# A change to a kernel

A Trainium2 kernel in raw Bass. Each change is traced through the code before it is run; then its result is given, and at the end why.

## The inputs

From the reference program:

~~~python
D_MODEL = 1024
BATCH = 1
SEQ = 1024
DEPTH = 1
CHUNK = 64
HG_HEADS = 4
HG_DK = 128
HG_DV = 128
HG_QK_W = HG_HEADS * HG_DK
HG_V_W = HG_HEADS * HG_DV
ATT_HEADS = 8
ATT_KV_HEADS = 2
ATT_GROUP = ATT_HEADS // ATT_KV_HEADS
ATT_DH = 64
ATT_Q_W = ATT_HEADS * ATT_DH
ATT_KV_W = ATT_KV_HEADS * ATT_DH
WINDOW = 128
WINDOW_CHUNKS = WINDOW // CHUNK
MIX_W = HG_V_W + ATT_Q_W
IN_WIDTHS = (HG_QK_W, HG_QK_W, HG_V_W, HG_V_W, ATT_Q_W, ATT_KV_W, ATT_KV_W)
IN_DIM = sum(IN_WIDTHS)
IN_SPLITS = tuple(sum(IN_WIDTHS[:i + 1]) for i in range(len(IN_WIDTHS) - 1))
N_BUCKETS = 32
MAX_DISTANCE = 128
N_GROUPS = 4
EXPERTS_PER_GROUP = 8
N_EXPERTS = N_GROUPS * EXPERTS_PER_GROUP
TOP_K = 2
D_EXPERT = 512
EXPERT_BLOCK = 256
ALPHA = (2.0 * DEPTH) ** 0.25
BETA = (8.0 * DEPTH) ** -0.25
EPS = 1e-5
kernel_name = "hybrid_hgrn2_swa_sink_hmoe_block"
_drawn_inputs = setup_inputs
def setup_inputs(seed: int = 0) -> dict:
    key = jax.random.key(seed)
    ks = jax.random.split(key, 24)
    L, D = DEPTH, D_MODEL
    def nrm(k, shape, scale):
        return jax.random.normal(k, shape, jnp.float32) * scale
    col_scale = jnp.concatenate([
        jnp.ones((2 * HG_QK_W,), jnp.float32), jnp.full((HG_V_W,), BETA, jnp.float32),
        jnp.ones((HG_V_W + ATT_Q_W + ATT_KV_W,), jnp.float32), jnp.full((ATT_KV_W,), BETA, jnp.float32)])
    return {
        "x": nrm(ks[0], (BATCH, SEQ, D), 1.0),
        "c": nrm(ks[1], (BATCH, D), 1.0),
        "w_in": nrm(ks[2], (L, D, IN_DIM), D ** -0.5) * col_scale,
        "b_in": nrm(ks[3], (L, IN_DIM), 0.02),
        "w_out": nrm(ks[4], (L, MIX_W, D), MIX_W ** -0.5) * BETA,
        "hg_lower": nrm(ks[5], (L + 1, HG_QK_W), 1.0),
        "hg_norm": 1.0 + nrm(ks[6], (L, HG_DV), 0.02),
        "attn_sinks": nrm(ks[7], (L, ATT_HEADS), 0.5),
        "rel_bias": nrm(ks[8], (N_BUCKETS, ATT_HEADS), 0.5),
        "ada_w": nrm(ks[9], (L, D, 6 * D), 0.5 * D ** -0.5),
        "ada_b": nrm(ks[10], (L, 6 * D), 0.02),
        "ln1_g": 1.0 + nrm(ks[11], (L, D), 0.02),
        "ln1_b": nrm(ks[12], (L, D), 0.02),
        "ln2_g": 1.0 + nrm(ks[13], (L, D), 0.02),
        "ln2_b": nrm(ks[14], (L, D), 0.02),
        "w_group": nrm(ks[15], (L, D, N_GROUPS), D ** -0.5),
        "b_group": nrm(ks[16], (L, N_GROUPS), 0.01),
        "w_sub": nrm(ks[17], (L, D, N_EXPERTS), D ** -0.5),
        "b_sub": nrm(ks[18], (L, N_EXPERTS), 0.01),
        "w1": nrm(ks[19], (L, N_EXPERTS, D, D_EXPERT), D ** -0.5),
        "w3": nrm(ks[20], (L, N_EXPERTS, D, D_EXPERT), D ** -0.5) * BETA,
        "w2": nrm(ks[21], (L, N_EXPERTS, D_EXPERT, D), D_EXPERT ** -0.5) * BETA,
    }
def setup_inputs(seed=0):
    import zlib
    import numpy as np
    out = dict(_drawn_inputs(seed))
    spreads = {}
    factors = {'b_in': 8.0,
     'hg_lower': 8.0,
     'hg_norm': 38.069,
     'attn_sinks': 64.0,
     'rel_bias': 8.0,
     'ada_b': 7.154,
     'ln1_g': 7.925,
     'ln1_b': 8.016,
     'ln2_g': 7.618,
     'ln2_b': 7.876,
     'b_group': 64.0,
     'b_sub': 64.0,
     'w_group': 5.041,
     'w_sub': 5.306,
     'w1': 4.964,
     'w3': 4.593,
     'w2': 4.613}
    for name, (base, spread) in spreads.items():
        noise = np.random.default_rng([zlib.crc32(name.encode()), seed]).standard_normal(out[name].shape)
        drawn = base * np.exp(spread * noise) if base else spread * noise
        out[name] = __import__('jax').numpy.asarray(drawn.astype(out[name].dtype))
    for name, factor in factors.items():
        out[name] = (out[name] * factor).astype(out[name].dtype)
    return out
~~~

## The kernel

This version passes the check below. Parts that the changes do not touch are left out, as marked.

~~~python
from contextlib import ExitStack
import numpy as np
import concourse.bass as bass
from concourse import mybir
P = 128
D = 1024
T = 1024
KD = D // P
NT = T // P
CHUNK = 64
HEADS = 4
HALF = 512
UNITS = HEADS * 2
LEVELS = [32, 16, 8, 4, 2, 1]
AH = 8
KVH = 2
GRP = 4
DH = 64
BAND = 192
DIFFS = 320
NG = 4
EPG = 8
DE = 512
BLK = 64
NE = 32
MAX_BLOCKS = 2 * T // BLK + NE
MAX_EXPERT = T // BLK
ALPHA = 2.0 ** 0.25
EPS = 1e-5
NEG = -1.0e30
SLOT = 4096
OUTS = [((1, 1024, 1024), "float32")]
def block_kernel(nc, x, c, w_in, b_in_row, b_in_cols, w_out, hg_lower_cols, hg_norm, attn_sinks, rel_bias,
# ... lines 34 to 36 left out
    ALU, ACT, AX = mybir.AluOpType, mybir.ActivationFunctionType, mybir.AxisListType
    ctx = ExitStack()
    with ctx:
        def sb(name, shape, dt=f32):
            return ctx.enter_context(nc.sbuf_tensor(name, shape, dt))
        def sem(name):
            return ctx.enter_context(nc.semaphore(name))
# ... lines 44 to 49 left out
        mean = sb("mean", [P, P])
        keep = sb("keep", [P, HALF], mybir.dt.bfloat16)
        modc = sb("modc", [P, 6, KD])
        adac = sb("adac", [P, 6, KD])
        cond = sb("cond", [P, KD])
        small = sb("small", [P, 1024])
        def slot(s):
            return ring[:, s * SLOT:(s + 1) * SLOT]
        mixT = ring[:, 4 * SLOT:6 * SLOT].rearrange("p (m t) -> p m t", m=8)
        hT = hx[:, :].rearrange("p (k t) -> p k t", k=KD)
        x2 = hx[:, :].rearrange("p (t d) -> p t d", t=NT)
        ident, tri = cf[:, 0:128], cf[:, 128:256]
        iota = cf[:, 2 * P:2 * P + MAX_BLOCKS]
        thresholds = cf[:, 2 * P + MAX_BLOCKS:2 * P + MAX_BLOCKS + MAX_EXPERT]
        token_id = cf[:, 2 * P + MAX_BLOCKS + MAX_EXPERT:]
        cut = [0]
        def part(n):
            cut[0] += n
            assert cut[0] <= 17792, cut[0]
            return area[:, cut[0] - n:cut[0]]
# ... lines 70 to 75 left out
        hg0 = cut[0]
        sg, fbuf, bcum, kbuf, score, qdec, kdec = (part(HALF) for _ in range(7))
        qbuf = [part(HALF) for _ in range(2)]
        ebuf = [part(HALF) for _ in range(2)]
        xbuf = [part(HALF) for _ in range(2)]
        state = part(8 * P).rearrange("p (c v) -> p c v", c=8)
        kdT, sq, rms = sa_all[0][:, 0:HALF], sa_all[1][:, 0:HALF], pto
        cut[0] = hg0
        xin = [part(D) for _ in range(2)] + [ring[:, 4 * SLOT + t * D:4 * SLOT + (t + 1) * D] for t in range(NT - 2)]
        xn = [part(D) for _ in range(2)]
        acc = [part(HALF) for _ in range(2)]
        adarow = part(2048)
        trep = area[:, 0:AH * DIFFS].rearrange("p (h m) -> p h m", h=AH)
        wide_masks = area[:, 3072:3072 + 7 * P].bitcast(i32)
        relb = kT
        cond_wide = area[:, 4096:4096 + KD * P].rearrange("p (k m) -> p k m", k=KD)
        hirow = part(HALF)
        onehot = sa_all[1][:, 0:DIFFS]
        rowbuf = pto
        cut[0] = 0
        gt1 = part(D)
        g1, b1 = part(D), part(D)
        xr = [part(D) for _ in range(2)]
        rbuf = [part(D) for _ in range(2)]
        h2T = [part(D) for _ in range(2)]
        wr = part(KD * 36).rearrange("p (k n) -> p k n", k=KD)
        br = part(36)
        lg = part(NT * 36).rearrange("p (t n) -> p t n", t=NT)
        oh = part(2 * NT * NE).rearrange("p (c t e) -> p c t e", c=2, t=NT)
        ohsum = part(NT * NE).rearrange("p (t e) -> p t e", t=NT)
        before = part(9 * NE).rearrange("p (t e) -> p t e", t=9)
        pos = part(NT * NE).rearrange("p (t e) -> p t e", t=NT)
        prod = part(2 * NT * NE)
        counted = part(NE * MAX_EXPERT).rearrange("p (e m) -> p e m", e=NE)
        blkcmp = part(MAX_BLOCKS * NE).rearrange("p (b e) -> p b e", b=MAX_BLOCKS)
        row_oh = part(2 * NT * BLK).rearrange("p (n r) -> p n r", r=BLK)
        blk_oh = part(2 * NT * MAX_BLOCKS).rearrange("p (n j) -> p n j", j=MAX_BLOCKS)
        cnt, nblk, bend, bstart, cend, shift, padding = (part(NE) for _ in range(7))
        row0f = part(MAX_BLOCKS)
        cut[0] = 0
        xg, xT, sl, hid, hidT, yo, gt2 = part(D), part(HALF), part(DE), part(DE), part(2 * P), part(HALF), part(HALF)
        g2 = part(D)
        b2 = xg
        late = [part(SLOT) for _ in range(3)]
        ya = [ring[:, t * D:(t + 1) * D] for t in range(NT)]
        yb = [ring[:, (NT + t) * D:(NT + t + 1) * D] for t in range(NT)]
        at = [0]
        def bit(*shape):
            n = int(np.prod(shape))
            at[0] += n
            assert at[0] <= 1024
            v = small[:, at[0] - n:at[0]]
            if len(shape) == 2:
                v = v.rearrange("p (a b) -> p a b", a=shape[0])
            return v
        stats = bit(2, 12)
        mv = bit(2, 2)
        rstd = bit(2, 1)
        lowc = bit(2, HEADS)
        lowd = bit(HEADS)
        lb, oml = bit(HEADS), bit(HEADS)
        bcols = bit(22)
        nbcols = bit(22)
        norm, eps = bit(1), bit(1)
        rel_src = bit(AH)
        carry = bit(P)
        sink = bit(AH)
        mx = bit(2, GRP)
        sums, esink, rden = bit(2, GRP), bit(2, GRP), bit(2, GRP)
        eblast = bit(8)
        ecols, mods = bit(1, KD), bit(2, KD)
        gmax, emax = bit(NT, 8), bit(NT, 8)
# ... lines 148 to 150 left out
        gexp = bit(NT, NG)
        psel, ex, den, wa, wb = bit(NT), bit(NT), bit(NT), bit(NT), bit(NT)
        eid = bit(2, NT)
        eidx = bit(2, NT)
# ... lines 155 to 167 left out
        ps = ctx.enter_context(nc.psum_tensor("ps", [P, 8 * 512], f32))
        def bank(b, n=1):
            return ps[:, b * 512:(b + n) * 512]
        diffs_d = nc.dram_tensor("diffs_d", [P, AH, DIFFS], f32).ap()
        gates_d = nc.dram_tensor("gates_d", [2, D], f32).ap()
        n2_d = nc.dram_tensor("n2_d", [T, D], f32).ap()
        y_d = nc.dram_tensor("y_d", [2 * T + BLK, D], f32).ap()
# ... lines 175 to 183 left out
        v_done, v_evac = sem("v_done"), sem("v_evac")
        z_done, z_act, z_dve, z_sig, q_dec = (sem(n) for n in ("z_done", "z_act", "z_dve", "z_sig", "q_dec"))
        var_ready, rstd_ready, rms_ready = sem("var_ready"), sem("rstd_ready"), sem("rms_ready")
        o_scaled = sem("o_scaled")
        h_ready, xv_evac = sem("h_ready"), sem("xv_evac")
        row_ready, sa_clear = sem("row_ready"), sem("sa_clear")
        s_done, s_shift, p_exp, p_ready, pt_done, pt_evac, o_done, o_evac, sa_read = (sem(n) for n in (
            "s_done", "s_shift", "p_exp", "p_ready", "pt_done", "pt_evac", "o_done", "o_evac", "sa_read"))
        f_ready, lf_ready, scanned, e_in, e_out, x_ready, gram_done, gram_read = (sem(n) for n in (
            "f_ready", "lf_ready", "scanned", "e_in", "e_out", "x_ready", "gram_done", "gram_read"))
        dec_out, kd_in, kd_out, kd_ready, kdt_done, kdt_evac, u_done, st_ready, ho_done, sq_ready, ms_done, head_out = (
            sem(n) for n in ("dec_out", "kd_in", "kd_out", "kd_ready", "kdt_done", "kdt_evac", "u_done", "st_ready",
                             "ho_done", "sq_ready", "ms_done", "head_out"))
        mix_done, mix_read, xr_in, r_in, n2_ready, n2_out, t2_done, t2_evac, rt_done, rt_read = (
            sem("mix_done"), sem("mix_read"), [sem("xr_in0"), sem("xr_in1")], sem("r_in"), sem("n2_ready"),
            [sem("n2_out0"), sem("n2_out1")], sem("t2_done"), sem("t2_evac"), sem("rt_done"), sem("rt_read"))
        pads_ready = sem("pads_ready")
        rexp_in, rexp_out, onehots, ranked, slots_ready, table_done, table_ready, plan_ready, rows_ready = (sem(n) for n in (
            "rexp_in", "rexp_out", "onehots", "ranked", "slots_ready", "table_done", "table_ready", "plan_ready", "rows_ready"))
        w1_in, w3_in, w2_in = ([sem(f"{n}_in{b}") for b in range(3)] for n in ("w1", "w3", "w2"))
        pick_ready = sem("pick_ready")
        xg_in, xg_t, xT_evac = sem("xg_in"), sem("xg_t"), sem("xT_evac")
        gu_done = [sem("gu_done0"), sem("gu_done1")]
        hid_ready, ht_evac = [sem("hid_ready0"), sem("hid_ready1")], [sem("ht_evac0"), sem("ht_evac1")]
        silu_out, ht_done, y_done, y_scaled, y_out = (sem(n) for n in ("silu_out", "ht_done", "y_done", "y_scaled", "y_out"))
        blocks_out, ys_in = sem("blocks_out"), [sem(f"ys_in{t}") for t in range(NT)]
        fin_rows, x2_scaled = sem("fin_rows"), sem("x2_scaled")
        nmr_ready, applied, gained, fin_ready, fin_out = (sem(n) for n in ("nmr_ready", "applied", "gained", "fin_ready", "fin_out"))
        v_chain, a_chain, p_chain = sem("v_chain"), sem("a_chain"), sem("p_chain")
        held = {0: ["ada0", "kv", "wo0"], 1: ["ada1", "aq", "hq"], 2: ["ada2", "hi", "hg"],
                3: ["ada3", "ada4", "ada6", "ada8", "ada10", "hf", "wo1"], 4: ["ada5", "ada7", "ada9", "ada11"]}
        place = {n: (s, i + 1) for s, names in held.items() for i, n in enumerate(names)}
        W_COL = {"hq": 0, "hf": 512, "hi": 1024, "hg": 1536, "aq": 2048, "kv": 2560}
        Z0 = 10
        Z_ALL = Z0 + 3 * UNITS
        SETS = 3
        W1, W3, W2 = [slot(1), slot(3), late[0]], [slot(2), slot(4), late[1]], [slot(0), slot(5), late[2]]
        def arrived(eng, name):
            s, n = place[name]
            eng.wait_ge(piece_in[s], 16 * n)
        def view(name, n=512):
            return slot(place[name][0])[:, 0:KD * n].rearrange("p (k f) -> p k f", k=KD)
        def halves(buf, w):
            v = buf.rearrange("p (n two w) -> p n two w", two=2, w=w)
            return v[:, :, 0, :], v[:, :, 1, :]
        w_in_v = w_in[0].rearrange("(p k) n -> p k n", p=P)
        ada_v = ada_w[0].rearrange("(p k) n -> p k n", p=P)
        block = ctx.enter_context(nc.Block())
        @block.sync
        def _(sp):
            def load(name, src, dst):
                s, n = place[name]
                sp.dma_start(dst, src).then_inc(piece_in[s], 16)
            def load_ada(n):
                load(f"ada{n}", ada_v[:, :, n * 512:(n + 1) * 512], view(f"ada{n}"))
            def load_z(name, n=512):
                load(name, w_in_v[:, :, W_COL[name]:W_COL[name] + n], view(name, n))
# ... lines 241 to 271 left out
            def load_gate_up(b, e):
                sp.dma_start(W1[b], w1[0][e].rearrange("o (p k) f -> (o p) (k f)", p=P)).then_inc(w1_in[b], 16)
                sp.dma_start(W3[b], w3[0][e].rearrange("o (p k) f -> (o p) (k f)", p=P)).then_inc(w3_in[b], 16)
            def load_down(b, e):
                sp.dma_start(W2[b].rearrange("p (k f) -> p k f", k=4),
                             w2[0][e].rearrange("o (k p) f -> (o p) k f", p=P)).then_inc(w2_in[b], 16)
            sp.wait_ge(z_done, Z_ALL)
            load_gate_up(0, slice(0, 1))
            sp.wait_ge(mix_done, NT)
            load_down(0, slice(0, 1))
            load_gate_up(1, slice(1, 2))
            load_down(1, slice(1, 2))
            sp.wait_ge(rows_ready, 1)
            for b in range(2):
                sp.wait_ge(n2_out[b], 16 * NT // 2)
            load_gate_up(2, slice(2, 3))
            sp.wait_ge(w1_in[2], 16)
            load_down(2, slice(2, 3))
            def load_expert(b, e, turn):
                last = sp.value_load(bendi[0:1, bass.ds(e - SETS, 1)], min_val=1, max_val=MAX_BLOCKS)
                sp.wait_ge(w3_in[b - 1], turn * 16 + (16 if b else 0))
                sp.wait_ge(gu_done[1], last)
                load_gate_up(b, bass.ds(e, 1))
                sp.wait_ge(w1_in[b], turn * 16 + 16)
                sp.wait_ge(y_done, last)
                load_down(b, bass.ds(e, 1))
# ... lines 298 to 303 left out
        def _(pool):
# ... lines 305 to 322 left out
            def gather():
                nc.gpsimd.indirect_dma_start(
                    out=xg[0:BLK, :], out_offset=None, in_=n2_d,
                    in_offset=bass.IndirectOffsetOnAxis(ap=pick[0:BLK, 0:1], axis=0)).then_inc(xg_in, 16)
# ... lines 327 to 341 left out
            for t in range(NT):
                for ch, buf in enumerate((ya, yb)):
                    nc.gpsimd.indirect_dma_start(
                        out=buf[t], out_offset=None, in_=y_d,
                        in_offset=bass.IndirectOffsetOnAxis(ap=yrowi[:, ch, t:t + 1], axis=0)).then_inc(ys_in[t], 16)
            pool.wait_ge(fin_rows, 16 * 4)
            for t in range(NT):
                pool.wait_ge(gained, t + 1)
                nc.gpsimd.tensor_tensor(ya[t], ya[t], b2, ALU.add).then_inc(fin_ready, 1)
        @block.scalar
        def _(act):
            n_link = [0]
            def link(ins):
                n_link[0] += 1
                ins.then_inc(a_chain, 1)
                act.wait_ge(a_chain, n_link[0])
            n_norm = [0]
            def root(s):
                n_norm[0] += 1
                act.wait_ge(var_ready, n_norm[0])
                link(nc.scalar.activation(rstd[:, s, :], mv[:, s, 1:2], ACT.Ln, bias=eps))
                nc.scalar.activation(rstd[:, s, :], rstd[:, s, :], ACT.Exp, scale=-0.5).then_inc(rstd_ready, 1)
            def evac_x(t):
                act.wait_ge(xt_done, t + 1)
                nc.scalar.activation(hT[:, 0:4, t * P:(t + 1) * P],
                                     bank(4 + 2 * (t % 2)).rearrange("p (k t) -> p k t", k=4), ACT.Copy).then_inc(xt_evac, 1)
            def sigmoid(z, col, dst, sem_out):
                act.wait_ge(z_done, z + 1)
                nc.scalar.activation(dst, bank(z % 2), ACT.Exp, bias=nbcols[:, col:col + 1], scale=-1.0).then_inc(z_act, 1)
                act.wait_ge(z_act, z + 1)
                link(nc.scalar.activation(dst, dst, ACT.Ln, bias=ones[:, 0:1]))
                nc.scalar.activation(dst, dst, ACT.Exp, scale=-1.0).then_inc(sem_out, 1)
# ... lines 374 to 383 left out
            act.dma_start(sink, attn_sinks.broadcast_to([P, AH])).then_inc(rows_in, 16)
            act.dma_start(hirow, b_in_row[:, 0:HALF].broadcast_to([P, HALF])).then_inc(rows_in, 16)
            act.dma_start(carry, b_in_row[:, HALF:640].broadcast_to([P, P])).then_inc(rows_in, 16)
            act.dma_start(rel_src[0:32], rel_bias).then_inc(rows_in, 16)
            for i, kind in enumerate((2, 5)):
# ... lines 389 to 415 left out
            def attn_exp(n):
                act.wait_ge(s_shift, n + 1)
                lo = CHUNK if n < 2 else 0
                v = sa_all[n % 2][:, 64:].rearrange("p (h k) -> p h k", h=GRP)[:, :, lo:]
                nc.scalar.activation(v, v, ACT.Exp)
                nc.scalar.activation(esink[:, n % 2, :], esink[:, n % 2, :], ACT.Exp).then_inc(p_exp, 1)
            def attn_evac(n):
                i, g = n // 2, n % 2
                act.wait_ge(pt_done, n + 1)
                last = nc.scalar.activation(pto, bank(4), ACT.Copy)
                if i:
                    last = nc.scalar.activation(ptp[CHUNK:P, :], bank(5)[CHUNK:P, 0:GRP * CHUNK], ACT.Copy)
                last.then_inc(pt_evac, 1)
            def attn_out(n):
                i, g = n // 2, n % 2
                act.wait_ge(o_done, n + 1)
                nc.scalar.activation(mixT[g * DH:(g + 1) * DH, 4:8, i * P:(i + 1) * P],
                                     bank(4)[g * DH:(g + 1) * DH, :].rearrange("p (j t) -> p j t", j=GRP),
                                     ACT.Copy).then_inc(o_evac, 1)
            def exp_level(u, lv):
                act.wait_ge(e_in, 6 * u + lv + 1)
                nc.scalar.activation(ebuf[lv % 2], ebuf[lv % 2], ACT.Exp).then_inc(e_out, 1)
            def gate_z(n):
                period, which = n // 3, n % 3
                h, half = period // 2, period % 2
                dst = (sg, qbuf[period % 2], mixT[:, h, half * HALF:(half + 1) * HALF])[which]
                if which == 0 and period:
                    act.wait_ge(f_ready, period)
                if which == 1 and period >= 2:
                    act.wait_ge(gram_read, 7 * (period - 1))
                sigmoid(Z0 + n, (4, 0, 12)[which] + h, dst, z_sig)
# ... lines 447 to 456 left out
            def rms_root(u):
                act.wait_ge(ms_done, u + 1)
                link(nc.scalar.activation(rms, bank(7), ACT.Ln, bias=eps))
                nc.scalar.activation(rms, rms, ACT.Exp, scale=-0.5).then_inc(rms_ready, 1)
# ... lines 461 to 505 left out
            for t in range(NT):
# ... lines 507 to 518 left out
                last.then_inc(t2_evac, 1)
                nc.scalar.activation(x2[:, t, :], x2[:, t, :], ACT.Copy, scale=ALPHA).then_inc(x2_scaled, 1)
            act.wait_ge(rexp_in, 1)
            nc.scalar.activation(gexp, gexp, ACT.Exp).then_inc(rexp_out, 1)
# ... lines 523 to 525 left out
            for half in range(2):
                act.dma_start(gt2[half * BLK:(half + 1) * BLK, :],
                              gates_d[1:2, half * HALF:(half + 1) * HALF].broadcast_to([BLK, HALF])).then_inc(fin_rows, 16)
            act.wait_ge(fin_rows, 16 * 3)
            act.dma_start(y_d[2 * T:2 * T + BLK, :].rearrange("r (h c) -> (r h) c", h=2), gt2).then_inc(y_out, 16)
            def evac_block(count):
                act.wait_ge(xg_t, count)
                for k in range(KD):
                    last = nc.scalar.activation(xT[:, k * BLK:(k + 1) * BLK], bank(0)[:, k * BLK:(k + 1) * BLK],
                                                ACT.Identity, bias=modc[:, 3, k:k + 1], scale=modc[:, 4, k:k + 1])
                last.then_inc(xT_evac, 1)
# ... lines 537 to 561 left out
            for t in range(NT):
                act.wait_ge(fin_ready, t + 1)
                act.dma_start(out[0, t * P:(t + 1) * P, :], ya[t]).then_inc(fin_out, 16)
            act.wait_ge(fin_out, 16 * NT)
        @block.vector
        def _(dve):
            n_link = [0]
            def link(ins):
                n_link[0] += 1
                ins.then_inc(v_chain, 1)
                dve.wait_ge(v_chain, n_link[0])
            V = nc.vector
            n_norm = [0]
            def normalise(src, dst, s, done=None):
                V.bn_stats(stats[:, s, 0:6], src[:, 0:512])
                link(V.bn_stats(stats[:, s, 6:12], src[:, 512:1024]))
                V.bn_aggr(mv[:, s, :], stats[:, s, :]).then_inc(var_ready, 1)
                n_norm[0] += 1
                dve.wait_ge(var_ready, n_norm[0])
                dve.wait_ge(rstd_ready, n_norm[0])
                ins = V.tensor_scalar(dst, src, mv[:, s, 0:1], rstd[:, s, :], ALU.subtract, ALU.mult)
                if done is None:
                    link(ins)
                else:
                    ins.then_inc(done, 1)
            def norm_stats(t):
                dve.wait_ge(x_in[t], 16)
                V.bn_stats(stats[:, t % 2, 0:6], xin[t][:, 0:512])
                link(V.bn_stats(stats[:, t % 2, 6:12], xin[t][:, 512:1024]))
                V.bn_aggr(mv[:, t % 2, :], stats[:, t % 2, :]).then_inc(var_ready, 1)
                n_norm[0] += 1
            def norm_apply(t):
                dve.wait_ge(rstd_ready, t + 1)
                if t >= 2:
                    dve.wait_ge(xt_done, t - 1)
                V.tensor_scalar(xn[t % 2], xin[t], mv[:, t % 2, 0:1], rstd[:, t % 2, :], ALU.subtract, ALU.mult).then_inc(xn_ready, 1)
                dve.wait_ge(xn_ready, t + 1)
            def ada_sum(n):
                arrived(dve, f"ada{n}")
                if n >= 2:
                    dve.wait_ge(mod_done, n - 1)
                a, w = acc[n % 2], view(f"ada{n}")
                link(V.tensor_scalar(a, w[:, 0, :], cond[:, 0:1], None, ALU.mult))
                for k in range(1, KD):
                    ins = V.scalar_tensor_tensor(a, w[:, k, :], cond[:, k:k + 1], a, ALU.mult, ALU.add)
                    if k < KD - 1:
                        link(ins)
                ins.then_inc(ada_summed, 1)
            def take_row(r):
                dve.wait_ge(mod_done, (5, 6, 11, 12)[r])
                if r:
                    dve.wait_ge(row_out, 16 * r)
                V.tensor_copy(rowbuf, bank(3)).then_inc(row_ready, 1)
            def evac_x(t):
                dve.wait_ge(xt_done, t + 1)
                V.tensor_copy(hT[:, 4:8, t * P:(t + 1) * P], bank(5 + 2 * (t % 2)).rearrange("p (k t) -> p k t", k=4)).then_inc(xv_evac, 1)
            def lower_bounds():
                dve.wait_ge(cols_in, 16 * 7)
                link(V.tensor_tensor(lowd, lowc[:, 0, :], lowc[:, 1, :], ALU.max))
                V.tensor_tensor(lowc, lowc, lowd[:, None, :].broadcast_to([P, 2, HEADS]), ALU.subtract).then_inc(lowexp, 1)
                dve.wait_ge(lowexp, 2)
                link(V.tensor_tensor(lowd, lowc[:, 0, :], lowc[:, 1, :], ALU.add))
                link(V.reciprocal(lowd, lowd))
                link(V.tensor_tensor(lb, lowc[:, 0, :], lowd, ALU.mult))
                link(V.tensor_scalar(oml, lb, -1.0, 1.0, ALU.mult, ALU.add))
                link(V.tensor_scalar(nbcols, bcols, -1.0, None, ALU.mult))
# ... lines 628 to 703 left out
            def attn_divide(n):
                i = n // 2
                lo = CHUNK if i == 0 else 0
                v = sa_all[n % 2][:, 64:].rearrange("p (h k) -> p h k", h=GRP)[:, :, lo:]
                dve.wait_ge(p_exp, n + 1)
                link(V.tensor_reduce(sums[:, n % 2, :], v, AX.X, ALU.add))
                link(V.tensor_tensor(sums[:, n % 2, :], sums[:, n % 2, :], esink[:, n % 2, :], ALU.add))
                link(V.reciprocal(rden[:, n % 2, :], sums[:, n % 2, :]))
                V.tensor_tensor(v, v, rden[:, n % 2, :, None].broadcast_to([P, GRP, BAND - lo]), ALU.mult).then_inc(p_ready, 1)
            def level_exponent(u, lv):
                w = LEVELS[lv]
                lo, hi = halves(bcum, w)
                elo, ehi = halves(ebuf[lv % 2], w)
                ref = lo[:, :, w - 1:w].broadcast_to([P, HALF // (2 * w), w])
                if lv == 1:
                    dve.wait_ge(scanned, u + 1)
                V.tensor_tensor(elo, ref, lo, ALU.subtract)
                V.tensor_tensor(ehi, hi, ref, ALU.subtract).then_inc(e_in, 1)
            def level_factors(u, lv):
                w = LEVELS[lv]
                klo, _ = halves(kbuf, w)
                _, qhi = halves(qbuf[u % 2], w)
                elo, ehi = halves(ebuf[lv % 2], w)
                xlo, xhi = halves(xbuf[lv % 2], w)
                dve.wait_ge(e_out, 6 * u + lv + 1)
                if lv >= 2:
                    dve.wait_ge(gram_done, 7 * u + lv)
                V.tensor_tensor(xlo, klo, elo, ALU.mult)
                V.tensor_tensor(xhi, qhi, ehi, ALU.mult).then_inc(x_ready, 1)
            def take_gram(u, s):
# ... lines 734 to 736 left out
                if s == 0:
                    if u:
                        dve.wait_ge(ho_done, u)
                    V.tensor_tensor(sc, g.rearrange("p (i t) -> p i t", i=4), ident[:, None, :].broadcast_to([P, 4, P]), ALU.mult).then_inc(gram_read, 1)
                else:
                    dve.wait_ge(gram_read, 7 * u + s)
# ... lines 743 to 747 left out
            def gate_z(n):
                z, ph, phalf = Z0 + n, n // 6, (n // 3) % 2
                dst = qbuf[phalf] if n % 3 == 1 else mixT[:, ph, phalf * HALF:(phalf + 1) * HALF]
                col = (0 if n % 3 == 1 else 12) + ph
                dve.wait_ge(z_sig, n + 1)
                V.scalar_tensor_tensor(dst, bank(z % 2), bcols[:, col:col + 1], dst, ALU.add, ALU.mult).then_inc(z_dve, 1)
# ... lines 754 to 763 left out
            def head_norm(u):
                dve.wait_ge(rms_ready, u + 1)
                dve.wait_ge(z_dve, 2 * u + 2)
                g = mixT[:, u // 2, (u % 2) * HALF:(u % 2 + 1) * HALF]
                V.tensor_tensor(rms, rms, bank(6), ALU.mult).then_inc(o_scaled, 1)
                dve.wait_ge(o_scaled, u + 1)
                V.scalar_tensor_tensor(g, g, norm[:, 0:1], rms, ALU.mult, ALU.mult).then_inc(head_out, 1)
# ... lines 771 to 869 left out
            for t in range(NT):
# ... lines 871 to 878 left out
                link(V.scalar_tensor_tensor(r, xr[t % 2], ALPHA, r, ALU.mult, ALU.add))
                normalise(r, x2[:, t, :], 0)
                link(V.tensor_tensor(x2[:, t, :], x2[:, t, :], g1, ALU.mult))
                link(V.tensor_tensor(x2[:, t, :], x2[:, t, :], b1, ALU.add))
                normalise(x2[:, t, :], r, 1, n2_ready)
                if t >= 2:
                    take_logits(t - 2)
# ... lines 886 to 928 left out
            link(V.tensor_tensor(blkcmp[0:1], blkcmp[0:1], padding[0:1, None, :].broadcast_to([1, MAX_BLOCKS, NE]), ALU.mult))
            link(V.tensor_reduce(row0f[0:1], blkcmp[0:1], AX.X, ALU.add))
            link(V.scalar_tensor_tensor(row0f[0:1], iota[0:1], float(BLK), row0f[0:1], ALU.mult, ALU.subtract))
            V.tensor_copy(row0i[0:1], row0f[0:1]).then_inc(rows_ready, 1)
            dve.wait_ge(rexp_out, 2)
            link(V.tensor_reduce(psel, gexp, AX.X, ALU.add))
            link(V.tensor_scalar(den, ex, 1.0, None, ALU.add))
            link(V.tensor_tensor(den, den, psel, ALU.mult))
            link(V.reciprocal(wa, den))
            link(V.tensor_tensor(wb, wa, ex, ALU.mult))
            dve.wait_ge(fin_rows, 16 * 3)
            dve.wait_ge(plan_ready, 1)
            total = dve.value_load(bendi[0:1, NE - 1:NE], min_val=1, max_val=MAX_BLOCKS)
            dve.sem_inc(y_scaled, 1)
            with dve.Fori(0, total) as j:
                for half in range(2):
                    f = slice(half * 2 * P, (half + 1) * 2 * P)
                    dve.wait_ge(silu_out, j * 2 + 1 + half)
                    V.tensor_tensor(hid[BLK:P, f], sl[BLK:P, f], bank(2 + half)[BLK:P, 0:2 * P], ALU.mult).then_inc(hid_ready[half], 1)
                    dve.wait_ge(ht_done, j * 2 + 1 + half)
                    V.tensor_copy(hidT[:, half * P:(half + 1) * P], bank(4 + half)[:, 0:P]).then_inc(ht_evac[half], 1)
                dve.wait_ge(y_done, j + 1)
                dve.wait_ge(y_out, j * 32 + 16)
                V.tensor_tensor(yo, bank(6), gt2, ALU.mult).then_inc(y_scaled, 1)
            dve.wait_ge(y_out, total * 32 + 16)
            dve.wait_ge(xg_in, total * 16 + 16)
            V.memset(stats[:, 0, 0:1], 0.0).then_inc(blocks_out, 1)
            dve.wait_ge(x2_scaled, NT)
            dve.wait_ge(blocks_out, 1)
            def combine(t):
                f, s = ya[t], t % 2
                dve.wait_ge(ys_in[t], 32)
                link(V.scalar_tensor_tensor(f, f, wa[:, t:t + 1], x2[:, t, :], ALU.mult, ALU.add))
                link(V.scalar_tensor_tensor(f, yb[t], wb[:, t:t + 1], f, ALU.mult, ALU.add))
                V.bn_stats(stats[:, s, 0:6], f[:, 0:512])
                link(V.bn_stats(stats[:, s, 6:12], f[:, 512:1024]))
                if t >= 2:
                    dve.wait_ge(applied, t - 1)
                V.bn_aggr(mv[:, s, :], stats[:, s, :]).then_inc(var_ready, 1)
                n_norm[0] += 1
            def deviation(t):
                s = t % 2
                dve.wait_ge(rstd_ready, n_norm[0] - (t < NT - 1))
                V.scalar_tensor_tensor(nmr[:, s, :], mv[:, s, 0:1], -1.0, rstd[:, s, :], ALU.mult, ALU.mult).then_inc(nmr_ready, 1)
            def gain(t):
                dve.wait_ge(applied, t + 1)
                V.tensor_tensor(ya[t], ya[t], g2, ALU.mult).then_inc(gained, 1)
            for t in range(NT + 1):
                if t < NT:
                    combine(t)
                if t:
                    deviation(t - 1)
                if t >= 2:
                    gain(t - 2)
            gain(NT - 1)
        @block.tensor
        def _(pe):
            M = nc.tensor.matmul
            def transposes(src, dst, n, step):
                v = src.rearrange("p (d k) -> p k d", k=step)
                for k in range(n):
                    last = nc.tensor.transpose(dst[:, k * P:(k + 1) * P], v[:, k, :], ident)
                return last
            def transpose_x(t):
                pe.wait_ge(xn_ready, t + 1)
                if t >= 2:
                    pe.wait_ge(xt_evac, t - 1)
                    pe.wait_ge(xv_evac, t - 1)
                transposes(xn[t % 2], bank(4 + 2 * (t % 2), 2), KD, KD).then_inc(xt_done, 1)
            def reduce_mod(n):
                pe.wait_ge(ada_summed, n + 1)
                kind, half = n // 2, n % 2
                if kind in (2, 5):
                    r = {4: 0, 5: 1, 10: 2, 11: 3}[n]
                    if r:
                        pe.wait_ge(row_ready, r)
                    M(bank(3), lhsT=ones[:], rhs=acc[n % 2], start=True, stop=False)
                    last = M(bank(3), lhsT=ones[0:1, :], rhs=adarow[0:1, r * 512:(r + 1) * 512], start=False, stop=True)
                else:
                    v = acc[n % 2].rearrange("p (m k) -> p k m", k=KD)
                    for k in range(KD):
                        last = M(bank(2)[half * 64:half * 64 + 64, kind * KD + k:kind * KD + k + 1],
                                 lhsT=v[:, k, :], rhs=ones[:, 0:1], start=True, stop=True)
                last.then_inc(mod_done, 1)
            def product_mod(n):
                if n == 0:
                    pe.wait_ge(cond_ready, 1)
                arrived(pe, f"ada{n}")
                if n >= 2:
                    pe.wait_ge(ada_summed, n - 1)
                for k in range(KD):
                    last = M(bank(2 + n % 2), lhsT=cond_wide[:, k, :], rhs=view(f"ada{n}")[:, k, :], start=(k == 0), stop=(k == KD - 1))
                last.then_inc(mod_done, 1)
            def bias_row(h):
                if h >= 2:
                    pe.wait_ge(trep_read, h - 1)
                M(bank(h % 2)[:, 0:DIFFS], lhsT=relb[0:32, h * P:(h + 1) * P], rhs=onehot[0:32, :], start=True, stop=True).then_inc(trep_done, 1)
            for n in range(4):
                product_mod(n)
# ... lines 1028 to 1040 left out
            def z_free(z):
                if z >= 2:
                    pe.wait_ge(z_act, z - 1)
                    turn = z - 2 - Z0
                    if turn >= 1:
                        pe.wait_ge(z_dve, 2 * (turn // 3) + turn % 3)
            def z_steps(z, stationary, half, ks):
                for k in ks:
                    last = M(bank(z % 2), lhsT=stationary[:, k], rhs=hT[:, k, half * HALF:(half + 1) * HALF],
                             start=(k == 0), stop=(k == KD - 1))
                if ks[-1] == KD - 1:
                    last.then_inc(z_done, 1)
# ... lines 1053 to 1065 left out
            def attn_scores(n):
                i, g = n // 2, n % 2
                pe.wait_ge(z_act, Z0)
                if n:
                    pe.wait_ge(sa_read, n)
                base, lo = g * DH, (CHUNK if i == 0 else 0)
                for j in range(GRP):
                    last = M(bank(2, 2)[:, j * 256 + lo:j * 256 + BAND],
                             lhsT=mixT[base:base + DH, 4 + j, i * P:(i + 1) * P],
                             rhs=kT[base:base + DH, i * P - CHUNK + lo:(i + 1) * P], start=True, stop=True)
                last.then_inc(s_done, 1)
            def attn_transpose(n):
# ... lines 1078 to 1082 left out
                for j in range(GRP):
                    last = nc.tensor.transpose(bank(4)[:, j * P:(j + 1) * P], p[:, 128 + j * BAND:256 + j * BAND], ident)
                if i:
                    for j in range(GRP):
                        last = nc.tensor.transpose(bank(5)[:, j * CHUNK:(j + 1) * CHUNK], p[0:CHUNK, j * BAND:j * BAND + P],
                                                   ident[0:CHUNK, 0:CHUNK])
                last.then_inc(pt_done, 1)
            def attn_values(n):
                i, g = n // 2, n % 2
                pe.wait_ge(pt_evac, n + 1)
                pe.wait_ge(v_evac, i + 1)
                base = g * DH
                o = bank(4)[base:base + DH, :]
                last = M(o, lhsT=vtok[:, i, 512 + base:512 + base + DH], rhs=pto, start=True, stop=(i == 0))
                if i:
                    last = M(o.rearrange("p (j t) -> p j t", j=GRP)[:, :, 0:CHUNK],
                             lhsT=vtok[CHUNK:P, i - 1, 512 + base:512 + base + DH],
                             rhs=ptp[CHUNK:P, :].rearrange("p (j t) -> p j t", j=GRP), start=False, stop=True)
                last.then_inc(o_done, 1)
            def gram(u, s):
# ... lines 1103 to 1113 left out
                for i in range(4):
# ... lines 1115 to 1117 left out
                    last = M(bank(4 + s % 2)[:, i * n:(i + 1) * n], lhsT=a[:, i * P:(i + 1) * P], rhs=rhs,
                             start=True, stop=True)
                last.then_inc(gram_done, 1)
            def decayed_keys(u):
                pe.wait_ge(kd_ready, u + 1)
                if u:
                    pe.wait_ge(st_ready, u)
                for i in range(4):
                    last = nc.tensor.transpose(bank(2)[:, i * P:(i + 1) * P], kdec[:, i * P:(i + 1) * P], ident)
                last.then_inc(kdt_done, 1)
            def state_updates(u):
                h, half = u // 2, u % 2
                pe.wait_ge(kdt_evac, u + 1)
                for cc in range(8):
                    i, r = cc // 2, (cc % 2) * CHUNK
                    last = M(bank(2 + cc % 2)[:, i * P:(i + 1) * P], lhsT=kdT[r:r + CHUNK, i * P:(i + 1) * P],
                             rhs=vtok[r:r + CHUNK, half * 4 + i, h * P:(h + 1) * P], start=True, stop=True)
                last.then_inc(u_done, 1)
            def head_product(u):
# ... lines 1137 to 1142 left out
                for i in range(4):
                    o = bank(6)[:, i * P:(i + 1) * P]
                    M(o, lhsT=vtok[:, half * 4 + i, h * P:(h + 1) * P], rhs=score[:, i * P:(i + 1) * P], start=True, stop=False,
                      skip_group_check=True)
                    for cc in (2 * i, 2 * i + 1):
                        last = M(bank(6)[:, cc * CHUNK:(cc + 1) * CHUNK], lhsT=state[:, cc, :], rhs=qdec[:, cc * CHUNK:(cc + 1) * CHUNK],
                                 start=False, stop=True, skip_group_check=True)
                last.then_inc(ho_done, 1)
            def mean_square(u):
                if u:
                    pe.wait_ge(rms_ready, u)
                pe.wait_ge(sq_ready, u + 1)
                M(bank(7), lhsT=mean[:], rhs=sq, start=True, stop=True).then_inc(ms_done, 1)
            arrived(pe, "hi")
            for i in range(NT):
# ... lines 1158 to 1215 left out
            def transpose_norm(t):
                pe.wait_ge(n2_ready, t + 1)
                if t:
                    pe.wait_ge(t2_evac, t)
                transposes(rbuf[t % 2], bank(4, 2), KD, KD).then_inc(t2_done, 1)
            def route(t):
                pe.wait_ge(t2_evac, t + 1)
                pe.wait_ge(r_in, 16 * 7)
                if t >= 2:
                    pe.wait_ge(rt_read, t - 1)
                for k in range(KD):
                    last = M(bank(6 + t % 2)[:, 0:36], lhsT=h2T[t % 2][:, k * P:(k + 1) * P], rhs=wr[:, k, :],
                             start=(k == 0), stop=(k == KD - 1))
                last.then_inc(rt_done, 1)
            for t in range(NT):
                if t >= 2:
                    pe.wait_ge(mix_read, t - 1)
                for half in range(2):
                    for m in range(8):
                        last = M(bank(2 * (t % 2) + half), lhsT=mixT[:, m, t * P:(t + 1) * P],
                                 rhs=wo[m // 4][:, m % 4, half * HALF:(half + 1) * HALF], start=(m == 0), stop=(m == 7))
                    if half == 0 and t >= 2:
                        route(t - 2)
# ... lines 1239 to 1244 left out
            pe.wait_ge(onehots, 1)
            M(bank(0)[:, 0:NT * NE], lhsT=tri, rhs=ohsum, start=True, stop=False)
            M(bank(0)[:, 0:NT * NE], lhsT=ones[:], rhs=before[:, 0:NT, :], start=False, stop=True)
            M(bank(1)[:, 0:NE], lhsT=ones[:], rhs=before[:, NT, :], start=True, stop=True).then_inc(ranked, 1)
            for n in range(2 * NT):
                pe.wait_ge(slots_ready, n + 1)
# ... lines 1251 to 1259 left out
            def transpose_tokens():
                v = xg[0:BLK, :].rearrange("p (d k) -> p k d", k=KD)
                for k in range(KD):
                    last = nc.tensor.transpose(bank(0)[:, k * BLK:(k + 1) * BLK], v[:, k, :], ident[0:BLK, 0:BLK])
                last.then_inc(xg_t, 1)
            pe.wait_ge(xg_in, 16)
            transpose_tokens()
            def transpose_hidden(half):
                pe.wait_ge(hid_ready[half], gated[half])
                pe.reg_add(gated[half], gated[half], 1)
                for k in (2 * half, 2 * half + 1):
                    last = nc.tensor.transpose(bank(4 + half)[:, (k % 2) * BLK:(k % 2 + 1) * BLK],
                                               hid[BLK:P, k * P:(k + 1) * P], ident[BLK:P, BLK:P])
                last.then_inc(ht_done, 1)
            def expert(i, b):
                w1v, w3v = (s[b].rearrange("p (k f) -> p k f", k=KD) for s in (W1, W3))
                w2v = W2[b].rearrange("p (k f) -> p k f", k=4)
                own = pe.value_load(nblki[0:1, bass.ds(i * SETS + b, 1)], min_val=1, max_val=MAX_EXPERT)
                with pe.Fori(0, own):
                    pe.wait_ge(w1_in[b], i * 16 + 16)
                    pe.wait_ge(w3_in[b], i * 16 + 16)
                    pe.wait_ge(xT_evac, blocks)
                    for half in range(2):
                        if half:
                            pe.wait_ge(xg_in, arrivals)
                            pe.reg_add(arrivals, arrivals, 16)
                            transpose_tokens()
                        f = slice(half * 2 * P, (half + 1) * 2 * P)
                        for k in range(KD):
                            if half and k == KD // 2:
                                transpose_hidden(0)
                            x_k = xT[:, k * BLK:(k + 1) * BLK]
                            M(bank(2 + half)[0:BLK, 0:2 * P], lhsT=x_k, rhs=w1v[:, k, f], start=(k == 0), stop=(k == KD - 1))
                            last = M(bank(2 + half)[BLK:P, 0:2 * P], lhsT=x_k, rhs=w3v[:, k, f], start=(k == 0), stop=(k == KD - 1))
                        last.then_inc(gu_done[half], 1)
                    pe.wait_ge(w2_in[b], i * 16 + 16)
                    pe.wait_ge(y_scaled, blocks)
                    for k in range(4):
                        if k == 1:
                            transpose_hidden(1)
                        if k % 2 == 0:
                            pe.wait_ge(ht_evac[k // 2], blocks)
                        for half in range(2):
                            last = M(bank(6)[half * BLK:(half + 1) * BLK, :], lhsT=hidT[:, k * BLK:(k + 1) * BLK],
                                     rhs=w2v[:, k, half * HALF:(half + 1) * HALF], start=(k == 0), stop=(k == 3))
                    last.then_inc(y_done, 1)
                    pe.reg_add(blocks, blocks, 1)
            with pe.Fori(0, NE // SETS) as i:
                for b in range(SETS):
                    expert(i, b)
            for b in range(NE % SETS):
                expert(NE // SETS, b)
def constants():
    i = np.arange(P)
    f = np.zeros((P, 2 * P + MAX_BLOCKS + MAX_EXPERT + NT), np.float32)
    f[:, :P] = np.eye(P)
    f[:, P:2 * P] = i[:, None] < i[None, :]
    f[:, 2 * P:2 * P + MAX_BLOCKS] = np.arange(MAX_BLOCKS)
    f[:, 2 * P + MAX_BLOCKS:2 * P + MAX_BLOCKS + MAX_EXPERT] = np.arange(MAX_EXPERT) * BLK
    f[:, 2 * P + MAX_BLOCKS + MAX_EXPERT:] = np.arange(NT)[None, :] * P + i[:, None]
    m = np.zeros((P, 7, P), np.int32)
    for n, w in enumerate(LEVELS):
        m[:, n + 1] = ((i[:, None] // (2 * w) == i[None, :] // (2 * w)) & (i[:, None] % (2 * w) < w)
                       & (i[None, :] % (2 * w) >= w))
    n = BAND - 1 - np.arange(DIFFS)
    side = (n < 0).astype(np.int32) * 16
    n = np.abs(n)
    far = np.minimum(8 + (np.log(np.maximum(n, 1) / 8) / np.log(128 / 8) * 8).astype(np.int32), 15)
    bucket = side + np.where(n < 8, n, far)
    onehot = (np.arange(32)[:, None] == bucket[None, :]).astype(np.float32)
    return f, m.reshape(P, 7 * P), onehot
def kernel(**inputs):
    import concourse.bacc as bacc
    from concourse.bass_utils import run_bass_kernel_spmd
    b_in = np.asarray(inputs["b_in"])
    tiles = b_in[0].reshape(22, P)
    heads = tiles[16:20].reshape(KVH, GRP, DH).transpose(1, 0, 2).reshape(GRP, P)
    low = np.asarray(inputs["hg_lower"])
    w_in = np.asarray(inputs["w_in"])
    order = np.arange(w_in.shape[2])
# ... lines 1340 to 1349 left out
    given["c_f32"], given["c_masks"], given["c_onehot"] = constants()
    nc = bacc.Bacc("TRN2", target_bir_lowering=False, num_devices=1)
    arrays, args = {}, []
    for name, a in given.items():
        arrays[f"in_{name}"] = a
        args.append(nc.dram_tensor(f"in_{name}", a.shape, mybir.dt.from_np(a.dtype), kind="ExternalInput").ap())
    args.append(nc.dram_tensor("out_0", OUTS[0][0], mybir.dt.float32, kind="ExternalOutput").ap())
# ... lines 1357 to 1360 left out
~~~

## The check

Each version is built for the chip and then run in the instruction-level simulator with its race detector on. The run must end, and the outputs must be finite and agree with the reference within bounds. A version can fail by a data race, a semaphore race, a deadlock, NaN or inf, wrong values, a read of memory that it has not written, or a refusal by the build. The simulator fills memory that was never written with NaN and refuses most reads of bytes that still belong to an earlier tile.

## Change 1, to the kernel above

~~~diff
--- before.py
+++ after.py
@@ -117,6 +117,7 @@
         g2 = part(D)
         b2 = xg
         late = [part(SLOT) for _ in range(3)]
+        diag = [late[0][:, t * 2 * P:(t + 1) * 2 * P] for t in range(NT)]
         ya = [ring[:, t * D:(t + 1) * D] for t in range(NT)]
         yb = [ring[:, (NT + t) * D:(NT + t + 1) * D] for t in range(NT)]
         at = [0]
@@ -208,6 +209,7 @@
         silu_out, ht_done, y_done, y_scaled, y_out = (sem(n) for n in ("silu_out", "ht_done", "y_done", "y_scaled", "y_out"))
         blocks_out, ys_in = sem("blocks_out"), [sem(f"ys_in{t}") for t in range(NT)]
         fin_rows, x2_scaled = sem("fin_rows"), sem("x2_scaled")
+        diag_ready, combined, sum_read = sem("diag_ready"), sem("combined"), sem("sum_read")
         nmr_ready, applied, gained, fin_ready, fin_out = (sem(n) for n in ("nmr_ready", "applied", "gained", "fin_ready", "fin_out"))
         v_chain, a_chain, p_chain = sem("v_chain"), sem("a_chain"), sem("p_chain")
         held = {0: ["ada0", "kv", "wo0"], 1: ["ada1", "aq", "hq"], 2: ["ada2", "hi", "hg"],
@@ -953,13 +955,16 @@
             dve.wait_ge(y_out, total * 32 + 16)
             dve.wait_ge(xg_in, total * 16 + 16)
             V.memset(stats[:, 0, 0:1], 0.0).then_inc(blocks_out, 1)
+            for t in range(NT):
+                V.tensor_scalar(diag[t][:, 0:P], ident, wa[:, t:t + 1], None, ALU.mult)
+                V.tensor_scalar(diag[t][:, P:2 * P], ident, wb[:, t:t + 1], None, ALU.mult).then_inc(diag_ready, 1)
             dve.wait_ge(x2_scaled, NT)
             dve.wait_ge(blocks_out, 1)
             def combine(t):
                 f, s = ya[t], t % 2
-                dve.wait_ge(ys_in[t], 32)
-                link(V.scalar_tensor_tensor(f, f, wa[:, t:t + 1], x2[:, t, :], ALU.mult, ALU.add))
-                link(V.scalar_tensor_tensor(f, yb[t], wb[:, t:t + 1], f, ALU.mult, ALU.add))
+                dve.wait_ge(combined, t + 1)
+                V.tensor_tensor(f, bank(2 * s, 2), x2[:, t, :], ALU.add).then_inc(sum_read, 1)
+                dve.wait_ge(sum_read, t + 1)
                 V.bn_stats(stats[:, s, 0:6], f[:, 0:512])
                 link(V.bn_stats(stats[:, s, 6:12], f[:, 512:1024]))
                 if t >= 2:
@@ -1309,6 +1314,16 @@
                     expert(i, b)
             for b in range(NE % SETS):
                 expert(NE // SETS, b)
+            for t in range(NT):
+                pe.wait_ge(ys_in[t], 32)
+                pe.wait_ge(diag_ready, t + 1)
+                if t >= 2:
+                    pe.wait_ge(sum_read, t - 1)
+                for half in range(2):
+                    f = slice(half * HALF, (half + 1) * HALF)
+                    M(bank(2 * (t % 2) + half), lhsT=diag[t][:, 0:P], rhs=ya[t][:, f], start=True, stop=False)
+                    last = M(bank(2 * (t % 2) + half), lhsT=diag[t][:, P:2 * P], rhs=yb[t][:, f], start=False, stop=True)
+                last.then_inc(combined, 1)
 def constants():
     i = np.arange(P)
     f = np.zeros((P, 2 * P + MAX_BLOCKS + MAX_EXPERT + NT), np.float32)
~~~

### Trace

1. Hunks in order.
 - `diag`: eight [P, 256] views of `late[0]`, the same bytes as `W1[2]`.
 - Three new semaphores: `diag_ready`, `combined`, `sum_read`.
 - Vector writes 16 scaled copies of `ident` after `blocks_out`.
 - `combine(t)` loses the `ys_in[t]` wait and two linked SBUF operations. It gains a `combined` wait, an add from `bank(2*s, 2)` and a `sum_read` self-wait.
 - TensorE gains a tail loop after the experts: four matmuls per token tile into banks 0,1 or 2,3, reading `diag`, `ya` and `yb`.

2. Extent of `diag`. The parts before `late` are xg 1024, xT 512, sl 512, hid 512, hidT 256, yo 512, gt2 512 and g2 1024, in all 4864 columns. `late[0]` is therefore 4864:8960. Tile 0 takes columns 0:256 of it, tile 4 takes 1024:1280 and tile 7 takes 1792:2048, all under 4096. Nothing new is allocated, and g2, gt2, xg (which is `b2`) and yo lie below 4864. The slices `[:, 0:P]` and `[:, P:2 * P]` are disjoint halves.

3. Can a W1[2] load or a matmul still use those bytes when Vector writes them? The static tail has NE % SETS = 2 experts, b=0 and b=1, so the last user of b=2 is expert 29 (i=9). TensorE waits `w1_in[2]` at 9*16+16 = 160 before reading it. Down-projection matmuls follow, then `y_done`. Vector runs `total` trips, each with `dve.wait_ge(y_done, j + 1)`, so the last trip sees every block's matmuls done. Matmuls complete in program order by the Trainium skill's TensorE page, so expert 29's reads are covered, and its DMA was observed through TensorE. The SP driver loop is left out. An expert 32 would index past `w1`, so a later b=2 load is not suggested. The reuse is ordered by `y_done`.

4. Who writes `wa`, `wb` and `ident` before the diagonals? `link(V.reciprocal(wa, den))` and `link(V.tensor_tensor(wb, wa, ex, ALU.mult))` both wait for completion, long before the block loop. `ident` is the constant already used for transposes. The scalars are [P,1] pointer operands from SBUF and the output is SBUF, which is legal. The 16 writes touch different bytes and need no links.

5. Does `diag_ready` cover both halves? Only the second `tensor_scalar` of a pair increments. Vector's queue is strict FIFO by the skill, and the first write is to the lower half. The stale-read warning on the VectorE page concerns a following operation on the same engine with no wait. Here the reader is TensorE, after a semaphore on a later Vector instruction, the shape already printed for `elo`/`ehi` with `e_in`. TensorE waits 1 for t=0, 4 for t=3 and 8 for t=7, against exactly eight increments.

6. Are `ya` and `yb` in place? Pool gathers two rows sets per tile, each `.then_inc(ys_in[t], 16)`, and TensorE waits 32, the full count of both. An intermediate count cannot satisfy it. The removed Vector wait returns through `combined`. The first Vector write to `ya[t]` is the add, after `combined >= t+1`, so TensorE's reads of `ya[t]` are over. `yb` is never rewritten.

7. Arithmetic. With lhsT equal to diag(wa), out[m, n] = sum over k of diag[k, m] * ya[k, n] = wa[m] * ya[m, n]. The second matmul adds wb[m] * yb[m, n], and Vector adds x2. The old sum was the same. Could an off-diagonal zero meet NaN? Every gathered row belongs to a routed token slot written by an expert block, and those had to be finite before, so the zeros contribute zero. Only fp32 rounding changes.

8. PSUM flags. Each output is one 512-column bank. `start=True, stop=False` clears the bank's bits over all four quadrants, and `start=False, stop=True` accumulates with no other group between them in that bank. No earlier open group remains: the gate groups in 2,3 ended with k = KD-1 and the transposes in bank 0 do not accumulate. The Vector add has one PSUM input and one SBUF input, fp32, written to SBUF, so it is legal.

9. Bank rotation. t=0 uses 0,1; t=1 uses 2,3; t=2 uses 0,1 after `sum_read >= 1`; t=7 uses 2,3 after `sum_read >= 6`, which is tile 5's read. Vector reads `bank(0,2)` or `bank(2,2)` under `combined`. The two engines never meet in one bank within the tail.

10. Banks against their block-loop readers. Banks 2,3 were read last by Scalar's silu and Vector's `hid` product. Vector's product is before the last `y_done` and waited on `silu_out`. TensorE waits `diag_ready`, so t=1 is clear. Bank 1 was last used in planning.
 Bank 0 is the doubtful one. The last block calls `transpose_tokens()` once more, bringing `xg_t` to total+1. `evac_block(count)` reads `bank(0)[:, k * BLK:(k + 1) * BLK]`. TensorE's last wait is `xT_evac >= total`, so if Scalar evacuates count total+1, no printed wait names that read before the t=0 matmul. Its position among silu and the `y_out` DMAs is in left-out lines. In time it is far off: the tail needs the final output DMAs, `blocks_out` and two gathers, while `xg_t` comes inside the last block. If Scalar skips that count, or issues it before something Vector awaits, the access is ordered. The printed code does not establish a race, yet does not shut the question either.

11. Cyclic waits? TensorE at t=0 needs `ys_in[0]` and `diag_ready`. Pool's gathers follow `blocks_out`, incremented by the memset before the diagonals. Vector's `combine(0)` needs `combined` 1, and `combine(2)` needs `combined` 3, which needs `sum_read` 1, already given. `deviation(t-1)` and `gain(t-2)` depend on Scalar as before. At t=7 the counts reach 8 and 8. No cycle is found.

12. The self-wait `dve.wait_ge(sum_read, t + 1)` orders `bn_stats` after the write of `f`. Scalar's in-place use of `ya[t]` still follows `var_ready`, `rstd_ready` and `nmr_ready`, after the statistics. `sum_read` has only Vector as incrementer, `combined` only TensorE and `diag_ready` only Vector, so no wait can be met by a foreign increment. Printed semaphores are a little over one hundred, and the change adds three more.

13. Weighing. The weight-buffer overlay closes by `dve.wait_ge(y_done, j + 1)`, the riskiest printed new access. The rotation closes by `pe.wait_ge(sum_read, t - 1)`. The remaining doubt is the surplus bank 0 evacuation, possible only under the unseen placement. The forecast is a pass, with a data race on bank 0 as the main alternative.

Verdict before the run: it passes the check (chance of passing: 66 in 100).

### Result

The version failed with a data race.

~~~text
PsumBankConflict: PSUM bank conflict (core 0): PE WRITE(ps) and the earlier Activation READ(ps) both use PSUM bank 0, partitions 0-31, and nothing orders them: the earlier instruction is Activation instruction #1036 and engine PE is only synchronized with Activation instructions through #1028.
Prior Instruction I-1230 : ACT Activation out=[dt.float32@area_set+1472:[[17792, 128], [1, 64]]] in=[dt.float32@ps_set+448:[[4096, 128], [1, 64]], dt.float32@modc_set+31:[[48, 128], [1, 1]], dt.float32@modc_set+39:[[48, 128], [1, 1]], 0] func=ActivationFunctionType.Identity  update:S[xT_evac]++1
Current Instruction I-5901 :  PE Matmult wait:S[diag_ready]>=1 out=[dt.float32@ps_set:[[4096, 128], [1, 512]]] in=[dt.float32@ring_set:[[24576, 128], [1, 512]], dt.float32@area_set+4864:[[17792, 128], [1, 128]]] start_tensor_calc=True stop_tensor_calc=False tile_size=(128, 128) tile_position=(0, 0) 
~~~

## Trying a fix

Step 10 named this fault: the read at ps_set+448 is k=7 of the surplus `evac_block`, Activation #1036, while PE knows Activation only through #1028 at the first tail matmul. PE must wait for that `xT_evac` increment; the advanced `blocks` register holds its count.

~~~diff
--- before.py
+++ after.py
@@ -1315,4 +1315,5 @@
             for b in range(NE % SETS):
                 expert(NE // SETS, b)
+            pe.wait_ge(xT_evac, blocks)
             for t in range(NT):
                 pe.wait_ge(ys_in[t], 32)
~~~

After the last block `blocks` is likely total + 1, since the first block waits with it for the first evacuation; its initial value is left out. The new wait then covers the surplus read of bank 0. It would deadlock without that evacuation, but the message shows a read beyond the last counted one. Banks 2 and 3 are ordered through `hid_ready`. A second fault hidden in the tail, such as one in left-out Scalar lines, is the smaller risk. Chance of passing: 88 in 100.

The patched version passed the check.

The run confirms that the added wait orders the surplus read of bank 0 and that no second fault follows; it was not run on a chip. The patch cures the fault and keeps the whole change. It gives up only an overlap in bank 0 that was unsafe. "PE must wait" is too strong: moving the sum off bank 0 would also serve. The start value of `blocks` was inferred, as the forecast says; the pass fits it.

## Why change 1 failed

The deciding rule is on the Trainium skill's PSUM page: guard by bank and quadrant, since a same-time access raises `PSUM_COLLISION`. Before the change, `pe.wait_ge(xT_evac, blocks)` in each block guarded the next write of bank 0, and no write to bank 0 followed the last block. Whether a chip would meet the fault is unclear. The matmul also waits for late gathers, so an overlap is unlikely, and no chip run shows one.

The trace in hindsight. Step 10 found the right pair: "no printed wait names that read before the t=0 matmul". It then let the pair go on elapsed time ("In time it is far off") and on the chance that Scalar skips the count or that Vector awaits something later. Elapsed time orders nothing. The clause "issues it before something Vector awaits, the access is ordered" is too wide: it holds where Vector awaits the increment of a later activation, but a `y_out` DMA issued after the read does not show the read complete.

The printed code gave enough to lean the other way. Each `transpose_tokens()` is followed by a later `pe.wait_ge(xT_evac, blocks)`, except the last. Its surplus group is real: one call before the experts and one in each block make total + 1 groups. Scalar's calls of `evac_block` are in left-out lines, so only the message shows that Scalar reads the surplus group. Neither the new TensorE loop nor Vector's printed tail waits on `xT_evac`. Step 13 then ranked this open access below the pass.

Step 9's claim that "The two engines never meet in one bank" speaks of Vector and TensorE and is true of them; it does not cover Scalar. The column total 4864 and the counts for `w1_in[2]`, `ys_in` and `diag_ready` recount correctly.

To carry over. When new work after a software-pipelined loop reuses a PSUM bank, find the reader of the last prefetched group and the wait that covers its completion. The loop's own guard may stop one group short, as it does here.
